# A change to a kernel

A Trainium2 kernel in Tile. Each change is traced through the code before it is run; then its result is given, and at the end why.

## The inputs

From the reference program:

~~~python
D_MODEL = 1024
BATCH = 1
SEQ = 256
DEPTH = 2
N_META = 16
CHUNK = 128
PAD = CHUNK
ROPE_THETA = 10000.0
EPS = 1e-6
LB_FLOOR = 1e-30
RET_HEADS = 4
RET_DK = 128
RET_DV = 256
HG_HEADS = 8
HG_DK = 128
HG_DV = 128
DA_HEADS = 8
DA_DH = 64
DA_DV = 2 * DA_DH
N_BRANCH = 3
BRANCH_WIDTH = 1024
D_FF = 2816
CONV_W = 3
Q_BLOCK = 128
MASK_VALUE = -1e30
RET_QK_W = RET_HEADS * RET_DK
RET_V_W = RET_HEADS * RET_DV
HG_K_W = HG_HEADS * HG_DK
HG_V_W = HG_HEADS * HG_DV
DA_QK_W = DA_HEADS * 2 * DA_DH
DA_V_W = DA_HEADS * DA_DV
IN_SPLITS = (RET_QK_W, RET_QK_W, RET_V_W, RET_V_W, HG_K_W, HG_K_W, HG_V_W, HG_V_W, DA_QK_W, DA_QK_W, DA_V_W, N_BRANCH * D_MODEL)
IN_WIDTH = sum(IN_SPLITS)
F32 = jnp.float32
MLA_HEADS = 4
MLA_Q_RANK = 256
MLA_KV_RANK = 128
MLA_NOPE = 64
MLA_ROPE = 32
MLA_V = 64
CONV_WIDTH = 256
CONV_K = 3
DSA_HEADS = 4
DSA_HEAD_DIM = 64
IDX_HEADS = 8
IDX_DIM = 32
DSA_TOPK_MAX = 256
GLA_HEADS = 4
GLA_DK = 32
GLA_DV = 64
GLA_GATE_RANK = 16
GLA_TAU = 16.0
def setup_inputs(seed=0):
    out = dict(first_inputs(seed))
    for name, value in second_inputs(seed + 1).items():
        if name != "x":
            out[name + "_2"] = value
    return out
def setup_inputs(seed=0):
    import zlib
    import numpy as np
    out = dict(_drawn_inputs(seed))
    spreads = {}
    factors = {'mla_q_norm_g_2': 6.956, 'mla_kv_norm_g_2': 3.991, 'gla_b_gate_2': 2.868}
    for name, (base, spread) in spreads.items():
        noise = np.random.default_rng([zlib.crc32(name.encode()), seed]).standard_normal(out[name].shape)
        drawn = base * np.exp(spread * noise) if base else spread * noise
        out[name] = __import__('jax').numpy.asarray(drawn.astype(out[name].dtype))
    for name, factor in factors.items():
        out[name] = (out[name] * factor).astype(out[name].dtype)
    return out
~~~

## The kernel

This version passes the check below. Parts that the changes do not touch are left out, as marked.

~~~python
import math
from collections import deque
from contextlib import ExitStack
import numpy as np
import concourse.bass as bass
import concourse.tile as tile
from concourse import mybir
from concourse._compat import with_exitstack
F32 = mybir.dt.float32
F32R = mybir.dt.float32r
BF16 = mybir.dt.bfloat16
U8 = mybir.dt.uint8
# ... lines 13 to 16 left out
P = 128
D = 1024
KD = D // P
SEQ = 256
NM = 16
NT = NM + SEQ
DEPTH = 2
DFF = 2816
KF = DFF // P
EPS = 1e-6
# ... lines 27 to 29 left out
BR1 = (1, 2, 0)
# ... lines 31 to 40 left out
for _n, _w in (("cq", 256), ("ckv", 128), ("krope", 32), ("cb", 256), ("cc", 256), ("cx", 256),
               ("dq", 256), ("dk", 64), ("dv", 64), ("iq", 256), ("ik", 32), ("iw", 8),
               ("gq", 128), ("gk", 128), ("gv", 256), ("glr", 16), ("gr", 256), ("gate", 4096)):
# ... lines 44 to 46 left out
def shape_constants():
    f = np.float32
    t = np.arange(NT, dtype=f)
# ... lines 50 to 55 left out
    same = (q[:, None] // NM) == (q[None, :] // NM)
# ... lines 57 to 67 left out
    cols = np.stack([inv2, sg2, even, 1.0 - even], axis=1)
    c1 = np.concatenate([ident, caus, metam, cda, sda, cre, sre, cols], axis=1).astype(f)
# ... lines 70 to 77 left out
    qq = np.arange(SEQ)
    gap = qq[None, :] - k[:, None]
    d0 = np.where(gap[:, None, :] >= 0, np.exp(lg[None, :, None] * np.maximum(gap, 0)[:, None, :]), 0.0) * sc
    dm = np.zeros((P, 2, SEQ))
# ... lines 82 to 89 left out
VECS = (("nmix", "norm_mix_g"), ("nffn", "norm_ffn_g"), ("nfin", "norm_final_g"), ("lb", "hg_lb"),
        ("sub", "da_subln_g"), ("amix", "attn_norm_g_2"), ("affn", "ffn_norm_g_2"), ("afin", "final_norm_g_2"),
# ... lines 92 to 94 left out
for _n, _w in (("nmix", 16), ("nffn", 16), ("nfin", 8), ("lb", 16), ("sub", 2), ("amix", 16), ("affn", 16),
# ... lines 96 to 101 left out
def weight_plan():
    units, chunks = {}, []
    def unit(key, kind, w, nk, cols):
        nf = sum(c[1] for c in cols)
        step = max(1, CHUNK // nf)
        for k0 in range(0, nk, step):
            n = min(step, nk - k0)
            chunks.append((n, nf, [(c[2] if len(c) > 2 else w, k0, n, c[0], c[1]) for c in cols]))
        units.setdefault(key, []).append((kind, nk, nf, -(-nk // step)))
    def feats(key, w, nk, c0, nf, first_k=False):
        c = c0
        while c < c0 + nf:
            wd = 512 if first_k and c == c0 and nf >= 512 else 256
            unit(key, "k" if wd == 512 else "f", w, nk, [(c, wd)])
            c += wd
    for li in range(DEPTH):
        w = ("w_in", li)
        o = dict(rq=0, rk=512, rv=1024, rg=2048, hq=3072, hf=4096, hi=5120, hg=6144, dq=7168, dk=8192, dv=9216, mg=10240)
        for g in range(2):
            for i, nm in enumerate(("hf", "hq", "hi", "hg")):
                feats((li, nm, g), w, KD, o[nm] + 512 * g, 512, first_k=(g == 0 and i == 0))
        for g in range(2):
            for nm in ("dk", "dq", "dv"):
                feats((li, nm, g), w, KD, o[nm] + 512 * g, 512)
        for nm in ("rk", "rq"):
            feats((li, nm, 0), w, KD, o[nm], 512)
        for g in range(2):
            for nm in ("rv", "rg"):
                feats((li, nm, g), w, KD, o[nm] + 512 * g, 512)
        for i, br in enumerate(BR1):
            for b in BR1[i + (i > 0):i + 2]:
                feats((li, "mg", b), w, KD, o["mg"] + 1024 * b, 1024)
            feats((li, "wb", br), ("w_branch", li, br), KD, 0, 1024)
        for i in range(2):
            unit((li, "wo", i), "k", ("w_out", li), KD, [(512 * i, 512)])
        for j in range(KF // 2):
            wf = ("w_ffn_in", li)
            if j == 0:
                unit((li, "fi", j), "k", wf, KD, [(0, 256), (DFF, 256)])
            else:
                unit((li, "fi", j), "f", wf, KD, [(256 * j, 256)])
# ... lines 143 to 145 left out
    for li in range(DEPTH):
        w = ("w_in_2", li)
        o = IN2
        unit((li, "2a"), "k", w, KD, [(o["iq"], 256), (o["cq"], 256)])
        unit((li, "2misc"), "f", w, KD, [(o["krope"], 32), (o["krope"] + 16, 16), (o["krope"], 16), (o["ik"], 40), (o["glr"], 24)])
        unit((li, "2b"), "f", w, KD, [(o["ckv"], 128), (o["dk"], 128)])
# ... lines 152 to 162 left out
        for i, br in enumerate(BR2):
            for b in BR2[i + (i > 0):i + 2]:
                feats((li, "2gate", b), w, KD, o["gate"] + 1024 * b, 1024)
            for c in (0, 512):
                unit((li, "2wb", br), "f", ("w_branch_2", li, br), 2, [(c, 512)])
# ... lines 168 to 179 left out
def lay_out(x):
# ... lines 181 to 183 left out
    for i, (nk, nf, srcs) in enumerate(chunks):
# ... lines 185 to 194 left out
    xt = xt.reshape(KD, P, NT).transpose(1, 0, 2).reshape(P, -1)
    out = {"ws": ws, "xv": np.concatenate(vec + [xt], axis=1), "cvw": conv.reshape(DEPTH, -1, P).transpose(2, 0, 1)}
    return {n: np.ascontiguousarray(v) for n, v in out.items()}
class Stream:
    def __init__(self, tc, src, chunks, raw_pool, hl_pool, raw_bufs, ahead):
        self.tc, self.nc = tc, tc.nc
        self.src, self.chunks = src, chunks
        self.raw_pool, self.hl_pool = raw_pool, hl_pool
        self.raw_bufs, self.ahead = raw_bufs, ahead
        self.raws, self.parts = {}, {}
        self.small = 4
        self.n_dma = self.n_split = self.n_get = 0
    def _dma(self):
# ... lines 208 to 210 left out
        raw = self.raw_pool.tile([P, BLOCK], F32, name="wraw", tag="wraw")
        for j, (nk, nf, _) in enumerate(self.chunks[i:i + 2]):
# ... lines 213 to 220 left out
    def _split(self):
# ... lines 222 to 227 left out
        raw = self.raws.pop(i)
        h = self.hl_pool.tile([P, nk, nf], F32R, name="wh", tag="wh")
        l = self.hl_pool.tile([P, nk, nf], F32R, name="wl", tag="wl")
        self.nc.scalar.activation(h, raw, AF.Copy)
        self.nc.vector.tensor_tensor(l, raw, h.bitcast(F32), ALU.subtract)
# ... lines 233 to 236 left out
    def get(self):
# ... lines 238 to 241 left out
        return self.parts.pop(i)
class Background:
    def __init__(self):
        self.lanes = [deque(), deque(), deque()]
        self.turn = 0
        self.credit = 0.0
    def add(self, g, lane=0, key=None):
# ... lines 249 to 268 left out
    def need(self, *keys):
        def left():
            return [l for l, q in enumerate(self.lanes) if any(k in keys for k, _ in q)]
# ... lines 272 to 275 left out
def kernel_body(ctx: ExitStack, tc: tile.TileContext, a: dict):
    nc = tc.nc
    V, S, T, G = nc.vector, nc.scalar, nc.tensor, nc.gpsimd
    PSUM = bass.MemoryType.PSUM
    const = ctx.enter_context(tc.tile_pool(name="const", bufs=1))
    rawp = ctx.enter_context(tc.tile_pool(name="rawp", bufs=RAWB))
# ... lines 282 to 290 stand in the diff
        return pools["act"].tile(list(shape), dt, name=name, tag="sm", bufs=24)
    def one(name, shape, dt=F32):
        return pools["act"].tile(list(shape), dt, name=name, tag=name, bufs=1)
    def psm(name, shape):
        return ps_mx.tile(list(shape), F32, name=name, tag="mx")
    tt, ts, stt = V.tensor_tensor, V.tensor_scalar, V.scalar_tensor_tensor
    b1 = ExitStack()
    pools["act"] = b1.enter_context(tc.tile_pool(name="act1", bufs=1))
    xv = const.tile([P, NVEC + KD * NT], F32, name="xv")
    vec, XR = xv[:, 0:NVEC], xv[:, NVEC:].rearrange("p (k t) -> p k t", t=NT)
    c1 = const.tile([P, 3 * P + 4 * NT + 4], F32, name="c1")
    cvw = const.tile([P, DEPTH, 4 * 2 * KF], F32, name="cvw")
    ident = c1[:, 0:P]
    o0 = 3 * P
    cda, sda = c1[:, o0:o0 + NT], c1[:, o0 + NT:o0 + 2 * NT]
    cre, sre = c1[:, o0 + 2 * NT:o0 + 3 * NT], c1[:, o0 + 3 * NT:o0 + 4 * NT]
    ccol = c1[:, o0 + 4 * NT:]
    lmask = const.tile([P, len(LEVELS), P], U8, name="lmask")
    ident_b = const.tile([P, P], BF16, name="ident_b")
    caus_b = const.tile([P, P], BF16, name="caus_b")
    metam_b = const.tile([P, P], BF16, name="metam_b")
# ... lines 312 to 319 stand in the diff
    units, chunks = weight_plan()
    st = Stream(tc, a["ws"], chunks, rawp, hlp, RAWB, AHEAD)
    bg = Background()
    def lin(key, xs, n, evac, nbg=1, each=None, mx=False):
        idx = 0
        for kind, nk, nf, nch in units[key]:
            nft = nf // P
            if kind == "k":
                pss = [ps_lin.tile([P, 512], F32, name="lin", tag="lin") for _ in range(nft)]
                k = 0
                for _ in range(nch):
                    h, l = st.get()
                    for kk in range(h.shape[1]):
                        xh, xl = xs(k)
                        for f in range(nft):
                            hf, lf = h[:, kk, f * P:(f + 1) * P], l[:, kk, f * P:(f + 1) * P]
                            T.matmul(pss[f][:, :n], hf, xh, start=(k == 0), stop=False)
                            T.matmul(pss[f][:, :n], lf, xh, start=False, stop=False)
                            T.matmul(pss[f][:, :n], hf, xl, start=False, stop=(k == nk - 1))
# ... lines 339 to 346 left out
            else:
                chs = [st.get() for _ in range(nch)]
                for f in range(nft):
                    ps = psm("linm", (P, 512)) if mx else ps_lin.tile([P, 512], F32, name="lin", tag="lin")
                    k = 0
                    for h, l in chs:
                        for kk in range(h.shape[1]):
                            xh, xl = xs(k)
                            hf, lf = h[:, kk, f * P:(f + 1) * P], l[:, kk, f * P:(f + 1) * P]
                            T.matmul(ps[:, :n], hf, xh, start=(k == 0), stop=False)
                            T.matmul(ps[:, :n], lf, xh, start=False, stop=False)
                            T.matmul(ps[:, :n], hf, xl, start=False, stop=(k == nk - 1))
# ... lines 359 to 369 left out
            S.preload_act_table_set(LNEXP)
    def sigmoid(pairs):
        act_batch([(o, i, AF.Sigmoid) for o, i in pairs])
    def silu(o, i, last):
        if last:
# ... lines 375 to 387 stand in the diff
    def split(h, l, x):
# ... lines 389 to 436 stand in the diff
        nc.sync.dma_start(xv[:, c:e], a["xv"][:, c:e])
        c = e
        if j < 4:
            st._dma()
    st._split()
# ... lines 442 to 444 left out
    lmf = t4("lmf", shape=(P, len(LEVELS), P))
# ... lines 446 to 448 left out
    for i, t in enumerate((ident_b, caus_b, metam_b)):
        V.tensor_copy(t, c1[:, i * P:(i + 1) * P])
    def rope_tile(out, ps, cR, sR, half, scale, q0=0):
        sw = t1("ropesw", shape=(P, NT - q0))
        out, cR, sR = out[:, q0:], cR[:, q0:], sR[:, q0:]
        for b in range(0, P, 2 * half):
            S.activation(sw[b:b + half], ps[b + half:b + 2 * half], AF.Copy, scale=scale)
            S.activation(sw[b + half:b + 2 * half], ps[b:b + half], AF.Copy, scale=scale)
        stt(out, ps, scale, cR, ALU.mult, ALU.mult)
        tt(sw, sw, sR, ALU.mult)
        tt(out, out, sw, ALU.add)
    def v_natural(vT, name):
        res = t4(name, shape=(P, 2, 4, P))
# ... lines 462 to 467 left out
    def mixer1(li, xp):
        q0 = NM - 2 if li + 1 == DEPTH else 0
        R = xp.R
        xp.normalize()
        S.preload_act_table_set(LNEXP)
        if li:
            h0, h1 = vcol("lb", 0, 8), vcol("lb", 8, 8)
# ... lines 475 to 477 left out
            for i, h in enumerate((h0, h1)):
                tt(lbt[:, i], h, m, ALU.subtract)
# ... lines 480 to 484 left out
            ts(lbt[:, 1], lbt[:, 1], LB_FLOOR, None, ALU.max)
        BH = {b: [None, None] for b in range(3)}
        BL = {b: [None, None] for b in range(3)}
        def new_branch(b, g):
            if BH[b][g] is None:
                BH[b][g] = t4(f"bh{b}{g}", F32R)
                BL[b][g] = t4(f"bl{b}{g}", F32R)
# ... lines 492 to 495 left out
        def hgrn(g, f, k, q, vT, gt):
            hs = range(4)
            m0 = 64 * g
            qf = t4("hqf")
            tt(qf, q, f, ALU.mult)
            at0 = t4("hat0", shape=(P, 4, SEQ))
            at1 = t1("hat1", shape=(P, 4, P))
            eb, ebt, o = {1: f}, t4("heb"), 0
            for s in (2, 4, 8, 16, 32, 64, 128):
                nb = (NT if s <= NM else SEQ) // s
                eb[s] = ebt.rearrange("p h t -> p (h t)")[:, o:o + 4 * nb].rearrange("p (h b) -> p h b", h=4)
                o += 4 * nb
# ... lines 508 to 519 left out
            def update(s):
# ... lines 521 to 523 left out
                nb = (NT - o) // (2 * s)
                for x, a0, c in ((k, 0, 1), (qf, s, 0)):
                    xv = x[:, :, o:].rearrange("p h (b c) -> p h b c", c=2 * s)[:, :, :, a0:a0 + s]
                    tt(xv, xv, ev[:, :, :, c:c + 1].to_broadcast([P, 4, nb, s]), ALU.mult)
# ... lines 528 to 579 left out
            for h in hs:
                r0 = m0 + 32 * (h // 2)
# ... lines 582 to 584 left out
            for hp in range(2):
                po = psm("hpo", (P, 2, 2, P))
                r0 = m0 + 32 * hp
# ... lines 588 to 598 left out
        def head_norm(po):
            p, n, w = po.shape
            sq, ms, u, r = t1("fsq", shape=(p, w)), sm("fms", (p, n)), sm("fu", (p, n)), sm("fr", (p, n))
# ... lines 602 to 612 left out
        def finish(dh, dl, x, sg=None, gcol=None):
            if gcol is None:
                o = t1("fg", shape=tuple(x.shape))
                tt(o, x, sg, ALU.mult)
                split(dh, dl, o)
            else:
                S.activation(dh, x, AF.Identity, scale=gcol)
                stt(dl, x, gcol, dh.bitcast(F32), ALU.mult, ALU.subtract)
# ... lines 621 to 692 left out
        def da(g, q, k, vT):
# ... lines 694 to 702 left out
            n0, n1 = NM + P, NT
            W = {}
            def soft(h):
# ... lines 706 to 709 left out
                p = t4("dap", shape=(P, 2, n0 + n1))
                nmx = sm("nmx", (P, 2, 2))
                sums = sm("dsum", (P, 2, 2))
                for m in range(2):
                    r0 = 64 * m
                    ps = psm("dps", (P, n0 + n1))
                    T.matmul(ps[:, 0:n0], q[r0:r0 + 64, h, NM:NM + P], k[r0:r0 + 64, h, 0:n0], start=True, stop=False)
                    T.matmul(ps[:, NM:n0], ident_b, caus_b, start=False, stop=True)
                    T.matmul(ps[:, n0:], q[r0:r0 + 64, h, NM + P:], k[r0:r0 + 64, h, :], start=True, stop=False)
                    T.matmul(ps[:, n0 + n0:], ident_b, caus_b, start=False, stop=True)
                    for i, sl in enumerate((slice(0, n0), slice(n0, n0 + n1))):
                        V.tensor_reduce(nmx[:, m, i:i + 1], ps[:, sl], AX.X, ALU.max, negate=True)
                        S.activation(p[:, m, sl], ps[:, sl], AF.Exp, bias=nmx[:, m, i:i + 1], accum_out=sums[:, m, i:i + 1])
                V.reciprocal(sums, sums)
                ts(sums[:, 1], sums[:, 1], nlam[:, 0:1], None, ALU.mult)
                for i, sl in enumerate((slice(0, n0), slice(n0, n0 + n1))):
                    ts(w[:, j, sl], p[:, 0, sl], sums[:, 0, i:i + 1], None, ALU.mult)
                    stt(w[:, j, sl], p[:, 1, sl], sums[:, 1, i:i + 1], w[:, j, sl], ALU.mult, ALU.add)
            def flip(hp):
                w = W.pop(hp)
                r0 = 64 * g + 32 * hp
                pm = psm("dpm", (P, SEQ))
                wm = t1("dwm", shape=(P, 2, 2, NM))
                for i in range(2):
                    V.tensor_copy(wm[:, i], w[:, :, i * n0:i * n0 + NM])
                    T.matmul(pm[r0:r0 + 32, i * P:(i + 1) * P], wm[:, i].rearrange("p j t -> p (j t)"), ident,
                             start=True, stop=True)
                wtm = t1("dwtm", shape=(P, 2, SEQ))
                for j in range(2):
                    ts(wtm[r0:r0 + 32, j], pm[r0:r0 + 32], ccol[r0:r0 + 32, 2 + j:3 + j], None, ALU.mult)
# ... lines 740 to 749 left out
            def values(hp, wtm, wts):
                r0 = 64 * g + 32 * hp
                po = psm("dpo", (P, 2, 2, P))
                for j in range(2):
                    h, wt = 2 * hp + j, wts[j]
                    for i in range(2):
# ... lines 756 to 758 left out
                        T.matmul(po[:, i, j], wtm[r0:r0 + 32, j, i * P:(i + 1) * P], dvst[r0:r0 + 32], start=False, stop=True)
# ... lines 760 to 779 left out
        def da_meta():
            p = t1("dmp", shape=(P, 2, P))
            nmx, sums = sm("nmx", (P, 2)), sm("dsum", (P, 2))
            for m in range(2):
                r0 = 64 * m
                ps = psm("dps", (P, P))
                T.matmul(ps, dm["q"][r0:r0 + 64].rearrange("p h t -> p (h t)"),
                         dm["k"][r0:r0 + 64].rearrange("p h t -> p (h t)"), start=True, stop=False)
                T.matmul(ps, ident_b, metam_b, start=False, stop=True)
                V.tensor_reduce(nmx[:, m:m + 1], ps, AX.X, ALU.max, negate=True)
                S.activation(p[:, m], ps, AF.Exp, bias=nmx[:, m:m + 1], accum_out=sums[:, m:m + 1])
            V.reciprocal(sums, sums)
            ts(sums[:, 1:2], sums[:, 1:2], nlam[:, 0:1], None, ALU.mult)
            w = t1("dmw", shape=(P, P))
            ts(w, p[:, 0], sums[:, 0:1], None, ALU.mult)
            stt(w, p[:, 1], sums[:, 1:2], w, ALU.mult, ALU.add)
# ... lines 796 to 803 left out
        for g in range(2):
            q, k, vT = (t4(f"d{n}") for n in ("q", "k", "v"))
            lin((li, "dk", g), xp.xs, NT, lambda i, ps: rope_tile(k[:, i], ps, cda, sda, 32, 1.0), 2)
            if q0:
                G.memset(q[:, :, 0:q0], 0.0)
            lin((li, "dq", g), from_t(xp.xs, q0), NT - q0, lambda i, ps: rope_tile(q[:, i], ps, cda, sda, 32, 0.125, q0), 2)
# ... lines 810 to 816 stand in the diff
        lin((li, "rq", 0), from_t(xp.xs, q0), NT - q0, lambda i, ps: rope_tile(rq[:, i], ps, cre, sre, 64, 1.0, q0), 2)
        rvst = one("rvst", [64, 2, P], F32)
        rsg = one("rsg", [P, 2, 4, NM], F32)
        def ret(g, vT, gt, rcd, rcm):
            vn = v_natural(vT, "rvn")
# ... lines 822 to 830 left out
            for j in range(2):
                V.tensor_copy(kmp[:, j, NM * j:NM * j + NM], rk[:, 2 * g + j, 0:NM])
            pm = psm("rpm", (P, 2, SEQ))
            r0 = 32 * g
            for j in range(2):
                T.matmul(pm[r0:r0 + 32, j], kmp[:, j], rq[:, 2 * g + j, NM:], start=True, stop=True)
            atm = t1("ratm", shape=(P, 2, SEQ))
            tt(atm[r0:r0 + 32], pm[r0:r0 + 32], rcm[r0:r0 + 32, 0:2 * SEQ].rearrange("p (a b) -> p a b", b=SEQ), ALU.mult)
            yield
            for j in range(2):
                h = 2 * g + j
                ps = psm("rps", (P, 3 * P))
                T.matmul(ps[:, 0:SEQ], rk[:, h, NM:NM + P], rq[:, h, NM:], start=True, stop=True)
                T.matmul(ps[:, SEQ:], rk[:, h, NM + P:], rq[:, h, NM + P:], start=True, stop=True)
                at = t1("rat", shape=(P, 3 * P))
                tt(at[:, 0:SEQ], ps[:, 0:SEQ], rcd[:, h], ALU.mult)
                tt(at[:, SEQ:], ps[:, SEQ:], rcd[:, h, 0:P], ALU.mult)
                yield
                po = psm("rpo", (P, 2, 2 * P))
                for i in range(2):
                    T.matmul(po[:, i], at[:, i * P:(i + 1) * P], vn[:, 0, 2 * j:2 * j + 2], start=True, stop=False)
                    if i:
                        T.matmul(po[:, i], at[:, SEQ:], vn[:, 1, 2 * j:2 * j + 2], start=False, stop=False)
                    T.matmul(po[:, i], atm[r0:r0 + 32, j, i * P:(i + 1) * P], rvst[r0:r0 + 32], start=False, stop=True)
# ... lines 855 to 858 left out
        def ret_meta(rcm):
            ps = psm("rps", (P, 64))
            km, qm = t1("rkm", shape=(P, 4, NM)), t1("rqm", shape=(P, 4, NM))
            V.tensor_copy(km, rk[:, :, 0:NM])
            V.tensor_copy(qm, rq[:, :, 0:NM])
            T.matmul(ps[0:64], km.rearrange("p h t -> p (h t)"), qm, start=True, stop=True)
            at = t1("rat", shape=(64, 64))
            tt(at, ps[0:64], rcm[0:64, 2 * SEQ:2 * SEQ + 64], ALU.mult)
# ... lines 867 to 871 left out
            pt = psm("fpt", (P, 2, 4, NM))
            for f in range(2):
                T.transpose(pt[:, f].rearrange("p h t -> p (h t)"), o[:, 0, f * P:(f + 1) * P], ident[0:64, 0:64])
            for g in range(2):
                for f in range(2):
# ... lines 877 to 883 stand in the diff
            vT, gt = t4("rv"), t4("rg")
            run_rows((li, "rv", g), vT, 2)
            run_rows((li, "rg", g), gt, 2, t0=q0)
            act_batch([(gt, gt, AF.Silu)])
            for j in range(2):
                for hf in range(2):
                    V.tensor_copy(rsg[:, hf, 2 * g + j], gt[:, 2 * j + hf, 0:NM])
            bg.add(ret(g, vT, gt, rcd, rcm), 1, ("r", g))
        bg.add(ret_meta(rcm), 1, "rm")
        y = [None, None]
        yH, yL = [None, None], [None, None]
        gates = {}
        def gate(b):
            sig = gates[b] = [t4("mg0"), t4("mg1")]
            def ev_g(i, ps):
                S.activation(sig[i // 4][:, i % 4, q0:], ps, AF.Copy)
                if i == KD - 1:
                    sigmoid([(t[:, :, q0:], t[:, :, q0:]) for t in sig])
            lin((li, "mg", b), from_t(xp.xs, q0), NT - q0, ev_g, 3)
        for bi, b in enumerate(BR1):
            for nb in BR1[bi + (bi > 0):bi + 2]:
                gate(nb)
            sig = gates.pop(b)
            if bi == 0:
                y = [t4("y0"), t4("y1")]
            bg.need(*{1: ("hm",), 2: ("dm",), 0: ("rm",)}[b])
            if bi == 2:
                yH = [t4(f"yh{i}", F32R) for i in range(2)]
                yL = [t4(f"yl{i}", F32R) for i in range(2)]
            def ev_b(i, ps):
                sg, yt = sig[i // 4][:, i % 4, q0:], y[i // 4][:, i % 4, q0:]
                if bi == 0:
                    tt(yt, ps, sg, ALU.mult)
                else:
                    tt(sg, ps, sg, ALU.mult)
                    tt(yt, yt, sg, ALU.add)
# ... lines 920 to 926 stand in the diff
                x = XR[:, j, q0:]
                tt(x, x, ps, ALU.add)
                xp2.tile(j, x)
            lin((li, "wo", i), lambda k: (yH[k // 4][:, k % 4, q0:], yL[k // 4][:, k % 4, q0:]), NT - q0, ev_o)
        return xp2
    def ffn1(li, xp, nxt, last):
        R, n = xp.R, xp.n
        xp.normalize()
        hH = [t4(f"fh{i}", F32R) for i in range(6)]
        hL = [t4(f"fl{i}", F32R) for i in range(6)]
        def conv(ps, ft, first):
            u = ps
            c = t1("cc", shape=(P, n))
            if first:
                u = t1("cu", shape=(P, n))
                tt(u, ps, R, ALU.mult)
            w = cvw[:, li]
            S.activation(c, u, AF.Identity, scale=w[:, 88 + ft:89 + ft], bias=w[:, 132 + ft:133 + ft])
            stt(c[:, 1:], u[:, :n - 1], w[:, 44 + ft:45 + ft], c[:, 1:], ALU.mult, ALU.add)
            stt(c[:, 2:], u[:, :n - 2], w[:, ft:ft + 1], c[:, 2:], ALU.mult, ALU.add)
# ... lines 947 to 961 left out
        t0 = n - SEQ if last else 0
        for i in range(2):
            def ev_o(f, ps):
                j = 4 * i + f
                x = XR[:, j, NM if last else 0:]
# ... lines 967 to 1001 stand in the diff
        pi = t1("pos_i", I32, (P, SEQ))
        psrc = a["positions_2"]
        nc.sync.dma_start(pi, bass.AP(tensor=psrc.tensor, offset=psrc.offset, ap=[[0, P], [1, SEQ]]))
        ang, n, r = (t1(f"pos_{x}", shape=(P, SEQ)) for x in "anr")
        V.tensor_copy(ang, pi)
        ts(ang, ang, ccol[:, 0:1], None, ALU.mult)
        big = 1.5 * 2.0 ** 23
        ts(n, ang, 1.0 / (2 * math.pi), big, ALU.mult, ALU.add)
        ts(n, n, -big, None, ALU.add)
# ... lines 1011 to 1013 left out
        stt(r, n, -c_1, ang, ALU.mult, ALU.add)
        stt(r, n, -c_2, r, ALU.mult, ALU.add)
        stt(r, n, -c_3, r, ALU.mult, ALU.add)
        lim = 3.1415925
        ts(r, r, lim, -lim, ALU.min, ALU.max)
        S.activation(n, r, AF.Sin)
        ts(sin2, n, ccol[:, 1:2], None, ALU.mult)
        stt(r, r, -1.0, r, ALU.mult, ALU.max)
        V.memset(hpi, math.pi / 2)
        S.activation(cos2, r, AF.Sin, scale=-1.0, bias=hpi)
    hpi = const.tile([P, 1], F32, name="hpi")
# ... lines 1025 to 1035 left out
    for li in range(DEPTH):
        nc.sync.dma_start(gup[104:120, li], a["gla_w_gate_up_2"][li])
    N2 = SEQ
# ... lines 1039 to 1042 left out
    def mixer2(li, xp):
        R = xp.R
# ... lines 1045 to 1048 left out
        def rows(dst, scale=1.0):
            def ev(i, ps):
                S.activation(dst[:, i], ps, AF.Copy, scale=scale)
            return ev
        def attention(b, scores, m0, m1, vn):
            for hp in range(2):
                po = psm("apo", (P, N2))
                for j in range(2):
                    h = 2 * hp + j
                    ps = psm("aps", (P, 3 * P))
                    for sl, qs, ks, mk, msl in ((slice(0, P), slice(0, P), slice(0, P), m0, slice(0, P)),
                                                (slice(P, 3 * P), slice(P, N2), slice(0, N2), m1,
                                                 slice(3 * P - m1.shape[-1], 3 * P))):
                        for x, (qt, kt) in enumerate(scores(h)):
                            T.matmul(ps[:, sl], qt[:, qs], kt[:, ks], start=(x == 0), stop=False)
                        T.matmul(ps[:, msl], ident_b, mk, start=False, stop=True)
                    p = t1("ap", shape=(P, 3 * P))
                    nmx, sums = sm("anmx", (P, 2)), sm("asum", (P, 2))
                    for i, sl in enumerate((slice(0, P), slice(P, 3 * P))):
                        V.tensor_reduce(nmx[:, i:i + 1], ps[:, sl], AX.X, ALU.max, negate=True)
                        S.activation(p[:, sl], ps[:, sl], AF.Exp, bias=nmx[:, i:i + 1], accum_out=sums[:, i:i + 1])
                    V.reciprocal(sums, sums)
                    for i, sl in enumerate((slice(0, P), slice(P, 3 * P))):
                        ts(p[:, sl], p[:, sl], sums[:, i:i + 1], None, ALU.mult)
# ... lines 1073 to 1084 left out
        iq, cq = w2("iq"), w2("cq")
        ikr, krr, glw = (t1(n, shape=(P, N2)) for n in ("ikr", "krr", "glw"))
        tab = t1("rtab", shape=(P, 2, N2))
        tt(tab[0:64, 0], cos2[0:64], R[0:64], ALU.mult)
        tt(tab[0:64, 1], sin2[0:64], R[0:64], ALU.mult)
        def ev_a(i, ps):
            tt((iq if i < 2 else cq)[:, i % 2], ps, R, ALU.mult)
        lin((li, "2a"), xp.raw, N2, ev_a)
        xp.norm(1)
        def ev_misc(i, ps):
# ... lines 1095 to 1099 left out
            for q in range(4):
                tt(ikr[32 * q:32 * q + 32], ps[64:96], R[64:96], ALU.mult)
            tt(glw[96:128], ps[96:128], R[96:128], ALU.mult)
# ... lines 1103 to 1106 left out
        def indexer():
# ... lines 1108 to 1111 left out
            ts(iw, pi[:, :, 0:8], 1.0 / 16, None, ALU.mult)
            s0, s1 = t1("is0", shape=(P, P)), t1("is1", shape=(P, N2))
            yield
            for h in range(8):
                r0 = 32 * (h % 4)
                ps = psm("ips", (P, 3 * P))
                qt, kt = iq[r0:r0 + 32, h // 4], ikr[r0:r0 + 32]
# ... lines 1119 to 1122 left out
                for i, (dst, sl) in enumerate(((s0, slice(0, P)), (s1, slice(P, 3 * P)))):
                    if h == 0:
                        ts(dst, rl[:, sl], iw[:, i, h:h + 1], None, ALU.mult)
                    else:
                        stt(dst, rl[:, sl], iw[:, i, h:h + 1], dst, ALU.mult, ALU.add)
# ... lines 1128 to 1130 left out
            for x, dst, n in ((s0, sel0, P), (s1, sel1, N2)):
# ... lines 1132 to 1139 left out
                ts(x, x, low, NEG, ALU.not_equal, ALU.mult)
# ... lines 1141 to 1143 left out
        ckv = t1("ckv", shape=(P, N2))
# ... lines 1145 to 1147 left out
        def ev_b(i, ps):
            if i == 0:
                tt(ckv, ps, R, ALU.mult)
            else:
                for q in range(2):
                    tt(dkr[64 * q:64 * q + 64], ps[0:64], R[0:64], ALU.mult)
                tt(dvT[64:128], ps[64:128], R[64:128], ALU.mult)
        lin((li, "2b"), xp.raw, N2, ev_b, each=lambda: xp.norm(1), mx=True)
        bg.add(indexer(), 0, 'ix')
        qh, ql = w2("mqh", F32R), w2("mql", F32R)
        kh, kl = w2("mkh", F32R, 1), w2("mkl", F32R, 1)
        sq = t1("msq", shape=(P, 2, N2))
        tt(sq, cq, cq, ALU.mult)
        sk = t1("msk", shape=(P, N2))
        tt(sk, ckv, ckv, ALU.mult)
        dq = w2("dq")
        lin((li, "2dq"), xp.raw, N2, lambda i, ps: stt(dq[:, i], ps, 0.125, R, ALU.mult, ALU.mult),
            each=lambda: xp.norm(2), mx=True)
        ms = psm("mms", (P, N2))
        for j in range(2):
            T.matmul(ms, ones[:, 2], sq[:, j], start=(j == 0), stop=(j == 1))
        Rq = rsqrt(ms, (P, N2), "mq")
        ms = psm("mms", (P, N2))
        T.matmul(ms, ones[:, 1], sk, start=True, stop=True)
        Rk = rsqrt(ms, (P, N2), "mk")
        for j in range(2):
            gc = vcol("mq", 2 * li + j)
            S.activation(qh[:, j], cq[:, j], AF.Identity, scale=gc)
            stt(ql[:, j], cq[:, j], gc, qh[:, j].bitcast(F32), ALU.mult, ALU.subtract)
        gc = vcol("mkv", li)
        S.activation(kh[:, 0], ckv, AF.Identity, scale=gc)
        stt(kl[:, 0], ckv, gc, kh[:, 0].bitcast(F32), ALU.mult, ALU.subtract)
        tq = t1("mtq", shape=(P, 2, N2))
# ... lines 1181 to 1186 stand in the diff
        lin((li, "2gqk"), xp.xs, N2, ev_g)
        gv, gr = w2("gv"), w2("gr")
        lin((li, "2gv"), xp.xs, N2, rows(gv))
        lin((li, "2gr"), xp.xs, N2, rows(gr))
        sg = w2("gsig")
        sigmoid([(sg, gr)])
        tt(gr, gr, sg, ALU.mult)
        def gla():
# ... lines 1195 to 1197 left out
            ts(z, pz, vcol("gb", li), None, ALU.add)
            stt(e, z, -1.0, z, ALU.mult, ALU.min)
            S.activation(e, e, AF.Exp)
            S.activation(e, e, AF.Ln, bias=1.0)
            stt(z, z, 0.0, e, ALU.min, ALU.subtract)
# ... lines 1203 to 1210 left out
            ts(sb[:, 0:N2], z, 1.0 / 16, None, ALU.mult)
            S.activation(eb[:, 0:N2], sb[:, 0:N2], AF.Exp)
            o, nb = 0, N2
            while nb > 2:
                sv = sb[:, o:o + nb].rearrange("p (b c) -> p b c", c=2)
                tt(sb[:, o + nb:o + nb + nb // 2], sv[:, :, 0], sv[:, :, 1], ALU.add)
                o, nb = o + nb, nb // 2
            S.activation(eb[:, N2:o + nb], sb[:, N2:o + nb], AF.Exp)
# ... lines 1219 to 1224 left out
            for s in (1, 2, 4, 8, 16, 32, 64):
# ... lines 1226 to 1242 left out
                nb = N2 // s
                ev = eb[:, o:o + nb].rearrange("p (b c) -> p b c", c=2)
                o += nb
                for x, a0, c in ((gk, 0, 1), (qf, s, 0)):
                    xv = x.rearrange("p (b c) -> p b c", c=2 * s)[:, :, a0:a0 + s]
                    tt(xv, xv, ev[:, :, c:c + 1].to_broadcast([P, nb // 2, s]), ALU.mult)
# ... lines 1249 to 1255 left out
            for hp in range(2):
# ... lines 1257 to 1268 left out
                ms = psm("gms", (P, N2))
                T.matmul(ms, bo64, s_, start=True, stop=True)
                r = rsqrt(ms, (P, N2), "gr")
                stt(o, o, vcol("gn", li), r, ALU.mult, ALU.mult)
# ... lines 1273 to 1276 left out
        def ev_q(i, ps):
            if i < 2:
                stt(qn[:, i], ps, msc, Rq, ALU.mult, ALU.mult)
# ... lines 1280 to 1316 left out
        def ev_cb(i, ps):
            y = t1("cy", shape=(P, N2))
            wc = [vcol("cw", 6 * li + 2 * j + i) for j in range(3)]
            u = cx[:, i]
            ts(y, u, wc[2], None, ALU.mult)
            stt(y[:, 1:], u[:, :N2 - 1], wc[1], y[:, 1:], ALU.mult, ALU.add)
            stt(y[:, 2:], u[:, :N2 - 2], wc[0], y[:, 2:], ALU.mult, ALU.add)
# ... lines 1324 to 1327 left out
        gates = {}
        def gate(b):
            sig = gates[b] = [w2("mg") for _ in range(4)]
            def ev_gate(i, ps):
                S.activation(half(sig, i), ps, AF.Copy)
                if i == KD - 1:
                    sigmoid([(t, t) for t in sig])
            lin((li, "2gate", b), xp.xs, N2, ev_gate, 2)
        for bi, b in enumerate(BR2):
            for nb in BR2[bi + (bi > 0):bi + 2]:
                gate(nb)
            sig = gates.pop(b)
            if bi == 0:
                y = [w2("y") for _ in range(4)]
            bg.need(b)
            if bi == 3:
                yH = [w2("yh", F32R) for _ in range(4)]
                yL = [w2("yl", F32R) for _ in range(4)]
            def ev_br(i, ps):
                sg, yt = half(sig, i), half(y, i)
                if bi == 0:
                    tt(yt, ps, sg, ALU.mult)
                else:
                    tt(sg, ps, sg, ALU.mult)
                    tt(yt, yt, sg, ALU.add)
# ... lines 1353 to 1359 stand in the diff
                tt(X(j), X(j), ps, ALU.add)
                xp2.tile(j, X(j))
            lin((li, "2wo", i), lambda k: (half(yH, k), half(yL, k)), N2, ev_o)
        return xp2
    gat = con2.tile([P, 4, 3, P], F32, name="gat")
# ... lines 1365 to 1369 left out
    class Output:
        def __init__(self):
            self.acc = t1("nacc", shape=(P, N2))
            self.pt = {}
            self.po = [[psm(f"po{i}{j}", (P, 4, P)) for j in range(2)] for i in range(2)]
        def tile(self, j, x):
            if j == 0:
                S.activation(self.acc, x, AF.Square)
            else:
                sq = t1("xsq", shape=(P, N2))
                S.activation(sq, x, AF.Square)
                tt(self.acc, self.acc, sq, ALU.add)
            xg = t1("xg", shape=(P, N2))
            S.activation(xg, x, AF.Identity, scale=vcol("afin", j))
            for i in range(2):
                T.transpose(self.po[i][j // 4][:, j % 4], xg[:, i * P:(i + 1) * P], ident)
        def finish(self):
            ms = ps_lin.tile([P, 512], F32, name="oms", tag="lin")
            for i in range(2):
                T.matmul(ms[:, i:i + 1], self.acc[:, i * P:(i + 1) * P], ones[:, 0, 0:1], start=True, stop=True)
            r = rsqrt(ms[:, 0:2], (P, 2), "or", lambda n, shape: sm(n, shape))
            for i in range(2):
                for j in range(2):
                    v = t1("ot")
                    if j:
                        S.activation(v, self.po[i][j], AF.Identity, scale=r[:, i:i + 1])
                    else:
                        ts(v, self.po[i][j].rearrange("p a c -> p (a c)"), r[:, i:i + 1], None, ALU.mult)
                    nc.sync.dma_start(a["out"][0, i * P:(i + 1) * P, 512 * j:512 * j + 512], v)
    def ffn2(li, xp, nxt):
        R = xp.R
# ... lines 1401 to 1403 left out
        for j in range(KF // 2):
            gs = {}
            def ev(i, ps):
                if i < 2:
                    g = t1("fg", shape=(P, N2))
                    if j < 2:
                        tt(g, ps, R, ALU.mult)
                    silu(g, g if j < 2 else ps, 2 * j + i == KF - 1)
                    gs[i] = g
                else:
# ... lines 1414 to 1416 left out
                    if j < 2:
                        tt(u, u, R, ALU.mult)
# ... lines 1419 to 1421 left out
        for i in range(2):
            def ev_o(f, ps):
                j = 4 * i + f
                tt(X(j), X(j), ps, ALU.add)
                nxt.tile(j, X(j))
            lin((li, "2fo", i), lambda k: (half(hH, k), half(hL, k)), N2, ev_o)
# ... lines 1428 to 1434 stand in the diff
    import concourse.bacc as bacc
    from concourse.bass_utils import run_bass_kernel_spmd
    nc = bacc.Bacc("TRN2", target_bir_lowering=False, num_devices=1)
    arrays, args = {}, {}
    inputs = {n: np.asarray(v) for n, v in inputs.items()}
    given = lay_out(inputs)
# ... lines 1441 to 1446 left out
    args["out"] = nc.dram_tensor("out_0_dram", (1, SEQ, D), F32, kind="ExternalOutput").ap()
# ... lines 1448 to 1451 left out
~~~

## The check

Each version is built for the chip and then run in the instruction-level simulator with its race detector on. The run must end, and the outputs must be finite and agree with the reference within bounds. A version can fail by a data race, a semaphore race, a deadlock, NaN or inf, wrong values, a read of memory that it has not written, or a refusal by the build. The simulator fills memory that was never written with NaN and refuses most reads of bytes that still belong to an earlier tile. Tile gives a tile its slot at its first write; tiles of one tag take their slots in the order in which the code first writes them, while other ready work may be reordered; a deadlock over slots is found when the kernel is built. The race detector takes semaphore waits and drains, with what follows from them, as order. Queue order serves between TensorE's matmuls and transposes, except in the row-tile case below; on another engine it does not order a compute instruction's write after an earlier compute instruction's read, whatever the distance. It also counts as data races, when nothing orders them, two engines on one PSUM bank and 32-partition quadrant, reads included; two matmuls from different row tiles of one tiling mode into one bank and quadrant; and two Pool instructions in which different Q7 cores both read or both write the same 16 partitions, the cores being counted from each operand's start partition. A wait on an engine's compute instruction covers its earlier compute instructions. Most reads of SBUF or PSUM bytes last written under another tensor's name are refused, padding included.

## Change 1, to the kernel above

~~~diff
--- before.py
+++ after.py
@@ -282,9 +282,11 @@
     hlp = ctx.enter_context(tc.tile_pool(name="hlp", bufs=HLB))
     ps_lin = ctx.enter_context(tc.tile_pool(name="ps_lin", bufs=4, space=PSUM))
     ps_mx = ctx.enter_context(tc.tile_pool(name="ps_mx", bufs=4, space=PSUM))
-    pools = {"n4": 23, "n1": 7}
+    pools = {"n4": 19, "n1": 7}
     def t4(name, dt=F32, shape=(P, 4, NT)):
         return pools["act"].tile(list(shape), dt, name=name, tag="t4", bufs=pools["n4"])
+    def x4(name, dt=F32, shape=(P, 4, NT)):
+        return const.tile(list(shape), dt, name=name, tag="x4", bufs=4)
     def t1(name, dt=F32, shape=(P, 512)):
         return pools["act"].tile(list(shape), dt, name=name, tag="t1", bufs=pools["n1"])
     def sm(name, shape, dt=F32):
@@ -312,8 +314,9 @@
     ones = const.tile([P, 3, P], F32, name="ones")
     for i, v in enumerate((D, P, 256)):
         V.memset(ones[:, i], 1.0 / v)
-    eps = const.tile([P, 1], F32, name="eps")
-    V.memset(eps, EPS)
+    eps = const.tile([P, 2], F32, name="eps")
+    V.memset(eps[:, 0:1], EPS)
+    V.memset(eps[:, 1:2], EPS * EPS)
     def vcol(name, i, w=1):
         c = VCOL[name] + i
         return vec[:, c:c + w]
@@ -375,13 +378,13 @@
             act_batch([(o, i, AF.Silu)])
         else:
             S.activation(o, i, AF.Silu)
-    def rsqrt(ms, shape, name, pool=t1):
+    def rsqrt(ms, shape, name, pool=t1, add=EPS):
         u = pool(name + "u", shape=shape)
         r0 = pool(name + "r0", shape=shape)
         r = pool(name + "r", shape=shape)
-        S.activation(u, ms, AF.Ln, bias=eps[:shape[0]])
+        S.activation(u, ms, AF.Ln, bias=eps[:shape[0], 0:1] if add == EPS else eps[:shape[0], 1:2])
         S.activation(r0, u, AF.Exp, scale=-0.5)
-        stt(u, ms, EPS, r0, ALU.add, ALU.mult)
+        stt(u, ms, add, r0, ALU.add, ALU.mult)
         stt(u, u, -0.5, r0, ALU.mult, ALU.mult)
         stt(r, u, 1.5, r0, ALU.add, ALU.mult)
         return r
@@ -389,48 +392,76 @@
         S.activation(h, x, AF.Copy)
         tt(l, x, h.bitcast(F32), ALU.subtract)
     class XPrep:
-        def __init__(self, gname, gi, n):
-            self.g, self.gi, self.n = gname, gi, n
+        def __init__(self, cols, n):
+            self.g, self.n = cols, n
             self.per = 4 if n > SEQ else 2
-            mk = t4 if n > SEQ else t1
-            self.h = [mk(f"xh{i}", F32R, (P, self.per, n)) for i in range(KD // self.per)]
-            self.l = [mk(f"xl{i}", F32R, (P, self.per, n)) for i in range(KD // self.per)]
-            self.h2 = self.l2 = None
             self.acc = t1("xacc", shape=(P, n))
+            self.h = [x4(f"xh{i}", F32R) for i in range(2)]
+            self.l = [x4(f"xl{i}", F32R) for i in range(2)]
             self.x = []
             self.R = None
+            self.done = 0
+        def square(self, acc, j, x, **kw):
+            if j == 0:
+                S.activation(acc, x, AF.Square, **kw)
+            else:
+                sq = t1("xsq", shape=(P, self.n))
+                S.activation(sq, x, AF.Square, **kw)
+                tt(acc, acc, sq, ALU.add)
         def tile(self, j, x):
             self.x.append(x)
-            gc = vcol(self.g, self.gi * KD + j)
             h, l = self.raw(j)
-            S.activation(h, x, AF.Identity, scale=gc)
-            stt(l, x, gc, h.bitcast(F32), ALU.mult, ALU.subtract)
-            if j == 0:
-                S.activation(self.acc, x, AF.Square)
-            else:
-                sq = t1("xsq", shape=(P, self.n))
-                S.activation(sq, x, AF.Square)
-                tt(self.acc, self.acc, sq, ALU.add)
+            S.activation(h, x, AF.Identity, scale=self.g[j])
+            stt(l, x, self.g[j], h.bitcast(F32), ALU.mult, ALU.subtract)
+            self.sums(j, x)
+        def mean(self, acc):
+            ms = psm("xms", (P, self.n))
+            T.matmul(ms, ones[:, 0], acc, start=True, stop=True)
+            return ms
+        def sums(self, j, x):
+            self.square(self.acc, j, x)
             if j == KD - 1:
-                ms = psm("xms", (P, self.n))
-                T.matmul(ms, ones[:, 0], self.acc, start=True, stop=True)
-                self.R = rsqrt(ms, (P, self.n), "xr", t1)
+                self.R = rsqrt(self.mean(self.acc), (P, self.n), "xr", t1)
         def normalize(self):
             mk = t4 if self.n > SEQ else t1
             self.h2 = [mk(f"xn{i}", F32R, (P, self.per, self.n)) for i in range(KD // self.per)]
             self.l2 = [mk(f"xm{i}", F32R, (P, self.per, self.n)) for i in range(KD // self.per)]
-            self.done = 0
         def norm(self, n):
             for j in range(self.done, min(KD, self.done + n)):
                 u = t1("xnu", shape=(P, self.n))
-                stt(u, self.x[j], vcol(self.g, self.gi * KD + j), self.R, ALU.mult, ALU.mult)
+                stt(u, self.x[j], self.g[j], self.R, ALU.mult, ALU.mult)
                 split(*self.xs(j), u)
                 self.done += 1
         def raw(self, k):
-            return self.h[k // self.per][:, k % self.per], self.l[k // self.per][:, k % self.per]
+            return self.h[k // 4][:, k % 4, 0:self.n], self.l[k // 4][:, k % 4, 0:self.n]
         def xs(self, k):
             return self.h2[k // self.per][:, k % self.per], self.l2[k // self.per][:, k % self.per]
-    xp = XPrep("nmix", 0, NT)
+    class XPrep2(XPrep):
+        def __init__(self, g1, g2, n):
+            both = const.tile([P, KD], F32, name="gboth")
+            for j in range(KD):
+                tt(both[:, j:j + 1], g1[j], g2[j], ALU.mult)
+            super().__init__([both[:, j:j + 1] for j in range(KD)], n)
+            self.g1 = g1
+            self.acc, self.acc2 = (const.tile([P, n], F32, name=f"xacc{i}") for i in range(2))
+            self.means = [const.tile([P, n], F32, name=f"xmean{i}") for i in range(2)]
+        def sums(self, j, x):
+            self.square(self.acc, j, x)
+            self.square(self.acc2, j, x, scale=self.g1[j])
+            if j == KD - 1:
+                m1, m2 = self.means
+                ts(m1, self.mean(self.acc), 1.0, None, ALU.mult)
+                stt(m2, m1, EPS, self.mean(self.acc2), ALU.mult, ALU.add)
+        def finish(self):
+            m1, m2 = self.means
+            self.R = rsqrt(m2, (P, self.n), "xr", t1, EPS * EPS)
+        def scale_x(self):
+            r = rsqrt(self.means[0], (P, self.n), "xr", t1)
+            for x, g in zip(self.x, self.g1):
+                stt(x, x, g, r, ALU.mult, ALU.mult)
+    def gains(name, li):
+        return [vcol(name, li * KD + j) for j in range(KD)]
+    xp = XPrep(gains("nmix", 0), NT)
     c = 0
     for j in range(0, KD, 2):
         e = NVEC + (j + 2) * NT
@@ -810,7 +841,7 @@
             run_rows((li, "dv", g), vT, 2)
             bg.add(da(g, q, k, vT), 1, ("d", g))
         bg.add(da_meta(), 1, "dm")
-        rq, rk = t4("rq"), t4("rk")
+        rq, rk = x4("rq"), x4("rk")
         lin((li, "rk", 0), xp.xs, NT, lambda i, ps: rope_tile(rk[:, i], ps, cre, sre, 64, 1.0), 2)
         if q0:
             G.memset(rq[:, :, 0:q0], 0.0)
@@ -877,7 +908,7 @@
                     dh, dl = (x[0][g].rearrange("p (h f) t -> p h f t", f=2)[:, :, f, 0:NM] for x in (BH, BL))
                     finish(dh, dl, pt[:, f, 2 * g:2 * g + 2], rsg[:, f, 2 * g:2 * g + 2])
             yield
-        rcd, rcm = t4("rcd", shape=(P, 4, SEQ)), t4("rcm", shape=(P, 2 * SEQ + 64))
+        rcd, rcm = x4("rcd", shape=(P, 4, SEQ)), x4("rcm", shape=(P, 2 * SEQ + 64))
         nc.sync.dma_start(rcd, a["rc"][:, 0:4 * SEQ].rearrange("p (h q) -> p h q", q=SEQ))
         nc.sync.dma_start(rcm, a["rc"][:, 4 * SEQ:])
         for g in range(2):
@@ -920,7 +951,7 @@
                 if bi == 2:
                     split(yH[i // 4][:, i % 4, q0:], yL[i // 4][:, i % 4, q0:], yt)
             lin((li, "wb", b), lambda k: (BH[b][k // 4][:, k % 4, q0:], BL[b][k // 4][:, k % 4, q0:]), NT - q0, ev_b, 3)
-        xp2 = XPrep("nffn", li, NT - q0)
+        xp2 = XPrep(gains("nffn", li), NT - q0)
         for i in range(2):
             def ev_o(f, ps):
                 j = 4 * i + f
@@ -967,35 +998,18 @@
                 tt(x, x, ps, ALU.add)
                 nxt.tile(j, x)
             lin((li, "fo", i), lambda k: (hH[k // 4][:, k % 4, t0:n], hL[k // 4][:, k % 4, t0:n]), n - t0, ev_o)
-    class FinalNorm:
-        def __init__(self, n):
-            self.n = n
-            self.acc = const.tile([P, n], F32, name="nacc")
-        def tile(self, j, x):
-            if j == 0:
-                S.activation(self.acc, x, AF.Square)
-            else:
-                sq = t1("xsq", shape=(P, self.n))
-                S.activation(sq, x, AF.Square)
-                tt(self.acc, self.acc, sq, ALU.add)
     for li in range(DEPTH):
         xp2 = mixer1(li, xp)
         last = li + 1 == DEPTH
-        xp = FinalNorm(SEQ) if last else XPrep("nmix", li + 1, NT)
+        xp = XPrep2(gains("nfin", 0), gains("amix", 0), SEQ) if last else XPrep(gains("nmix", li + 1), NT)
         ffn1(li, xp2, xp, last)
     b1.close()
-    pools["n1"] = 46
+    pools["n1"] = 37
     con2 = ctx.enter_context(tc.tile_pool(name="con2", bufs=1))
     pools["act"] = ctx.enter_context(tc.tile_pool(name="act2", bufs=1))
     def X(j):
         return XR[:, j, NM:]
-    ms = psm("xms", (P, SEQ))
-    T.matmul(ms, ones[:, 0], xp.acc, start=True, stop=True)
-    R = rsqrt(ms, (P, SEQ), "xr")
-    xp = XPrep("amix", 0, SEQ)
-    for j in range(KD):
-        stt(X(j), X(j), vcol("nfin", j), R, ALU.mult, ALU.mult)
-        xp.tile(j, X(j))
+    xp.finish()
     cos2 = const.tile([P, SEQ], F32, name="cos2")
     sin2 = const.tile([P, SEQ], F32, name="sin2")
     def rotary_tables():
@@ -1181,6 +1195,8 @@
         msc = 96.0 ** -0.5
         stt(tq[:, 0], cos2, msc, Rq, ALU.mult, ALU.mult)
         stt(tq[:, 1], sin2, msc, Rq, ALU.mult, ALU.mult)
+        if li == 0:
+            xp.scale_x()
         gq, gk = (t1(n, shape=(P, N2)) for n in ("gq", "gk"))
         def ev_g(i, ps):
             S.activation((gq, gk)[i], ps, AF.Copy, scale=(32.0 ** -0.5, 1.0)[i])
@@ -1353,7 +1369,7 @@
                 if bi == 3:
                     split(half(yH, i), half(yL, i), yt)
             lin((li, "2wb", b), lambda k: (CH[b][:, k], CL[b][:, k]), N2, ev_br, 2)
-        xp2 = XPrep("affn", li, N2)
+        xp2 = XPrep(gains("affn", li), N2)
         for i in range(2):
             def ev_o(f, ps):
                 j = 4 * i + f
@@ -1428,7 +1444,7 @@
     for li in range(DEPTH):
         xp2 = mixer2(li, xp)
         last = li + 1 == DEPTH
-        xp = Output() if last else XPrep("amix", li + 1, N2)
+        xp = Output() if last else XPrep(gains("amix", li + 1), N2)
         ffn2(li, xp2, xp)
     xp.finish()
 def kernel(**inputs):
~~~

### Trace

1. The hunks, in order.
   - H1: `pools["n4"]` 23→19, plus a new helper `x4` (pool `const`, tag `x4`, 4 slots, F32 by default).
   - H2: `eps` becomes [P, 2], with EPS*EPS in column 1.
   - H3: `rsqrt` takes `add` and picks an eps column.
   - H4: `XPrep` takes gain columns. Its raw h/l tiles move from t4/t1 to x4, sliced `0:self.n`. `XPrep2` is new, with const tiles `gboth`, `xacc0/1` and `xmean0/1`.
   - H5: `rq`, `rk` move from t4 to x4. H6: `rcd`, `rcm` do the same.
   - H7: constructor call of `xp2` in mixer1.
   - H8: `FinalNorm` and the separate final-norm pass are removed; `XPrep2` is used on the last layer; `n1` 46→37; `xp.finish()` is added.
   - H9: `xp.scale_x()` in mixer2 for li 0.
   - H10, H11: constructor calls.

2. H2 and H3. Both columns of `eps` are written by `V.memset` before any `rsqrt`. The bias operands `eps[:shape[0], 0:1]` and `1:2` are [P,1] SBUF columns, which ACTIVATE takes as a per-partition pointer. `add` is an immediate. EPS*EPS = 1e-12 is a normal fp32 value. Closed by `V.memset(eps[:, 1:2], EPS * EPS)`.

3. H4 and H8, the algebra. Let r1 = (m1+e)^-1/2 and x1 = x·g1·r1. Then mean(x1²) = A2·r1², where A2 is the mean of (g1 x)². The combined factor r1·(A2·r1²+e)^-1/2 equals (A2 + e·(m1+e))^-1/2 = (A2 + e·m1 + e²)^-1/2. `stt(m2, m1, EPS, self.mean(self.acc2), ALU.mult, ALU.add)` gives e·m1 + A2, and `finish` adds EPS*EPS. The gain g1·g2 is in `gboth`. The formula agrees. That `stt` has one PSUM input and one SBUF input, within the one-PSUM-input limit in the Trainium skill's "PSUM — Partial Sum Buffer".

4. Does `XPrep2` leave a tile unwritten? `super().__init__` makes a t1 `xacc` which is then replaced. It is never written, so it takes no slot. `xacc0/1` are written at j == 0 by the Square into `acc`, before the adds. Closed.

5. Order in tag x4, mixer1 li 0. First writes are xh0, xl0 at j=0, xh1, xl1 at j=4, then rk, rq, rcd, rcm, then the four tiles of `xp2`. For rk to be written, the raw tiles must have no later reader: the printed lins at that stage read `xp.xs`, and `norm` reads `self.x`. For `xp2`, rq/rk/rcd/rcm must be finished. `bg.need("rm")` at bi 2 drains lane 1, where `ret(0)`, `ret(1)` and `ret_meta` were added in that order. x4 therefore holds at most four live tiles on the printed lines.

6. Now tag t4 with 19 slots. Four slots went to x4, and the four tiles moved out are the raw tiles early and rq/rk/rcd/rcm later. The question is whether every t4 peak coincides with those tiles being live. Early in `ret(1)`, with h2/l2 4, branches 1 and 2 8, branch 0 of g 0 2, rv and rg 2, rvn 1 and mg0 of branch 1 1, the sum is 18, which fits.

7. The gate loop. BR1 = (1, 2, 0). At bi 0, `BR1[bi + (bi > 0):bi + 2]` is BR1[0:2] = (1, 2), so `gate(1)` and `gate(2)` both run before `wb` of branch 1. Each makes `[t4("mg0"), t4("mg1")]`: mg0 is first written at i=0 and mg1 at i=4 by `S.activation(sig[i // 4]...)`. At the write of mg1 in `gate(2)`, these t4 tiles have readers still to come:
   - xn0, xn1, xm0, xm1: 4. `normalize` uses `mk = t4` because NT > SEQ, and `gate(0)` at bi 1 reads them through `from_t(xp.xs, q0)`.
   - bh10, bh11, bl10, bl11 (branch 1): 4, read by `lin((li, "wb", 1), ...)`, which comes next. If hgrn were unfinished, its inputs would be live instead.
   - mg of branch 1: 2, read in `ev_b` at bi 0.
   - mg of branch 2: 2, read in `ev_b` at bi 1.
   That is 12.

8. Branches 2 and 0 add to the 12. If `da` and `ret` are finished, BH/BL of branch 2 are 4 (read at bi 1) and of branch 0 are 4 (read at bi 2). Total 20, against 19.

9. Could an unfinished background job make the count smaller? A pending `da(g)` keeps q, k and vT, all `t4(f"d{n}")`, which is 3 in place of 2. A pending `ret(g)` keeps rv and rg, both already written by `run_rows`, which is 2 in place of 2; once begun it holds rg and `rvn` (v_natural makes a t4). Each (branch, g) pair thus costs at least 2 slots in every state. The total is at least 20 whatever the pumping of the lanes. Lines left out can only add t4 tiles.

10. Does the same count fit the passing code? Finished state: 20, then y0 and y1 written in `wb` at bi 0 make 22, which is ≤ 23. Once `ret_meta` was done, rq, rk, rcd and rcm had returned their four slots to t4, and the gates and y used them. In the new code those slots return to x4, where mg and y cannot take them. This answers the question of step 6: the peak at the gates lies after the moved tiles die, so the swap 23→19 is not neutral.

11. What follows. mg1 of `gate(2)` needs a slot. Some t4 tile must be released first, but every holder's last reader (wb of 1, `gate(0)`, wb of 2 and 0) comes later than that first write. `wb` of branch 1, which would release five or more, can release bh1/bl1 only after its evacuations write y0, and mg only after its evacuations write y0 and y1, also t4 tiles that stand after mg1 in the tag's order. The wait is circular, with no schedule avoiding it, and the build finds it in li 0.

12. The rest, briefly. In H9, `scale_x` rewrites X in place with the `means[0]` rsqrt; earlier `norm` calls read the unscaled x, and whether all eight are done rests on `each` lines partly left out. H8 takes n1 to 37; the second-half t1 count cannot be formed from the printed lines. Const growth is about 17 KiB, against the same amount taken from t4.

13. Ranking: the t4 shortage at the second gate is certain and met at build, before any value or race could be seen. The n1 count and the `norm`/`scale_x` order are only possible and later. The forecast is a slot deadlock reported while the kernel is built.

Verdict before the run: it deadlocks (chance of passing: 5 in 100).

### Result

The version deadlocked.

~~~text
DeadlockException: Deadlock detected!
Tile mg1_4497 (needed by I-4657, InstActivation from kernel.py::930) is waiting for a slot of tag 't4' of pool 'act1' (bufs=19); all of that tag's slots are held by bh00_3897, bh01_4219, bh10_1585, bh11_2417, bh20_2658, bh21_3228, bl00_3898, bl01_4220, bl10_1586, bl11_2418, bl20_2659, bl21_3229, mg0_4099, mg0_4496, mg1_4100, xm0_168, xm1_169, xn0_166, xn1_167.
Tile lin_4761 (needed by I-4762, InstMatmult from kernel.py::359) is waiting for a slot of tag 'lin' (without tag= or offset=, a tile's tag is its name) of pool 'ps_lin' (bufs=4); all of that tag's slots are held by lin_4632, lin_4658, lin_4694, lin_4720.
Tile wh_4813 (needed by I-4815, InstActivation from kernel.py::231) is waiting for a slot of tag 'wh' (without tag= or offset=, a tile's tag is its name) of pool 'hlp' (bufs=5); all of that tag's slots are held by wh_4626, wh_4684, wh_4688, wh_4751, wh_4755.
Tile wraw_4759 (needed by I-4760, InstDMACopy from kernel.py::219) is waiting for a slot of tag 'wraw' (without tag= or offset=, a tile's tag is its name) of pool 'rawp' (bufs=3); all of that tag's slots are held by wraw_4568, wraw_4630, wraw_4692.
If the tiles on a line above must be live at the same time, raise bufs= for their tag or give some of them another tag.
  line 1464, in kernel: with tile.TileContext(nc) as tc:
~~~

## Trying a fix

Steps 7 to 11 found this: mg1_4497 needs a twentieth t4 slot while 12 bh/bl, four xn/xm, mg0_4099, mg1_4100 and mg0_4496 hold all 19. The repair must put the gates in x4's four slots, once ret_meta has freed them.

~~~diff
--- before.py
+++ after.py
@@ -922,9 +922,10 @@
             bg.add(ret(g, vT, gt, rcd, rcm), 1, ("r", g))
         bg.add(ret_meta(rcm), 1, "rm")
+        bg.need("rm")
         y = [None, None]
         yH, yL = [None, None], [None, None]
         gates = {}
         def gate(b):
-            sig = gates[b] = [t4("mg0"), t4("mg1")]
+            sig = gates[b] = [x4("mg0"), x4("mg1")]
             def ev_g(i, ps):
                 S.activation(sig[i // 4][:, i % 4, q0:], ps, AF.Copy)
~~~

t4 then peaks near the gates at 4 + 12 + y0, y1 = 18 of 19. x4 holds two gates; gate(0) follows the wb of branch 1, and xp2 follows all gates. Draining ret before gate(1) keeps rq, rk, rcd and rcm from waiting behind mg0. No space is added. The main risk is the second half, where 37 t1 slots replace 46 and the same kind of reuse may have been lost; that count rests on left-out lines. Chance of passing: 66 in 100.

The patched version passed the check.

The run confirms that `t4` with 19 slots, `x4` with four and 37 `t1` slots suffice in this build; the patched version was not run on a chip. It cures the fault. The need for `bg.need("rm")` was not tested alone; it places all remaining `ret` steps before the gate lins in the code's order. "must put the gates in x4's four slots" is too strong: more `t4` slots, given space, would also serve. "from waiting behind mg0" is reversed: `mg0` would wait for those tiles.

## Why change 1 failed

The rule is that a tag needs as many slots as it has tiles that must be live at one time; it comes from the build, which refuses code in which a write waits for a slot and every holder of that tag can be released only after that write. Before the change 23 slots covered the gates: with `ret_meta` done the count is 20 tiles, and at most 22 with `y0` and `y1`.

On a chip. The build stops while the instructions are being ordered, so no program exists and nothing reaches a chip.

The trace in hindsight. The forecast was right. Steps 7 and 8 and the tag's order in step 11 decided it.

Step 11 is false where it says that `wb` of branch 1 can release its mg tiles only after its evacuations write `y0` and `y1`: `mg0` of branch 1 is last read by `ev_b` at i = 3, before `y1` is first written at i = 4. The circle still closes, because `y0` already stands after `mg1` in the tag's order.

Step 12 is false where it says "Const growth is about 17 KiB". The `x4` slots alone are 4 × 4352 = 17408 bytes per partition; four [P, 256] tiles less `nacc` add 3072, and `gboth` and `eps` 36, so it is about 20 KiB before padding.

Step 9 rests on left-out lines of `da` and `ret`; the message shows all twelve branch tiles already held. Step 10 takes `ret_meta` as done by the gates, which is not printed either, and its 22 is an upper bound for tiles live at once, as `mg0` of branch 1 is read for the last time before `y1` is first written.

The patched version keeps `scale_x` and n1 at 37 and passed, so neither of step 12's two doubts was a fault.

To carry over. When slots move from a shared tag to a new one, recount the old tag at its later peaks, such as gates made ahead of their use, because the moved tiles may already be dead there and their slots were being reused.
